# A change to a kernel

A Trainium2 kernel in raw Bass. Each change is traced through the code before it is run; then its result is given, and at the end why.

## The inputs

From the reference program:

~~~python
D_MODEL = 1024
BATCH = 1
SEQ = 256
DEPTH = 2
DEC_BATCH = 8
DEC_SEQ = 8
PAST_LEN = 2048
PAGE_SIZE = 128
BRANCH_W = D_MODEL // 2
H_A = 4
DH_A = BRANCH_W // H_A
H_B = 4
DH_B = BRANCH_W // H_B
H_C = 4
DH_C = BRANCH_W // H_C
W_D = BRANCH_W
CONV_W = 3
N_BRANCH = 4
D_FF = 4 * D_MODEL
CHUNK = 64
ROPE_BASE = 10000.0
LN_EPS = 1e-5
NEG_BIG = -1e30
GATE_CLAMP = 1.0 - 1e-6
ALPHA = (2 * DEPTH) ** 0.25
BETA = (8 * DEPTH) ** -0.25
SPLIT_SIZES = (BRANCH_W,) * 4 + (H_A, H_A) + (BRANCH_W,) * 4 + (BRANCH_W,) * 4 + (BRANCH_W,) * 3
P_IN = 15 * BRANCH_W + 2 * H_A
kernel_name = 'hybrid_mlstm_ret_hgrn2_conv_step'
_drawn_inputs = setup_inputs
def setup_inputs(seed: int = 0) -> dict:
    key = jax.random.key(seed)
    ks = jax.random.split(key, 32)
    f32 = jnp.float32
    nrm = lambda k, s: jax.random.normal(k, s, f32)
    return {
        'x_prompt': nrm(ks[0], (BATCH, SEQ, D_MODEL)),
        'x_sample': nrm(ks[1], (DEC_BATCH, DEC_SEQ, D_MODEL)),
        'state_mlstm_C': 0.5 * nrm(ks[2], (DEPTH, DEC_BATCH, H_A, DH_A, DH_A)),
        'state_mlstm_n': 0.5 * nrm(ks[3], (DEPTH, DEC_BATCH, H_A, DH_A)),
        'state_mlstm_m': 2.0 + nrm(ks[4], (DEPTH, DEC_BATCH, H_A)),
        'state_ret': nrm(ks[5], (DEPTH, DEC_BATCH, H_B, DH_B, DH_B)),
        'state_hgrn': 0.5 * nrm(ks[6], (DEPTH, DEC_BATCH, H_C, DH_C, DH_C)),
        'state_conv': nrm(ks[7], (DEPTH, DEC_BATCH, CONV_W - 1, W_D)),
        'w_in': nrm(ks[8], (DEPTH, D_MODEL, P_IN)) * D_MODEL ** -0.5,
        'b_mlstm_gate': jnp.concatenate([0.1 * nrm(ks[9], (DEPTH, H_A)),
                                         jnp.linspace(3.0, 6.0, H_A, dtype=f32)[None, :] + 0.1 * nrm(ks[10], (DEPTH, H_A))], axis=-1),
        'norm_a': 1.0 + 0.05 * nrm(ks[11], (DEPTH, BRANCH_W)),
        'norm_b': 1.0 + 0.05 * nrm(ks[12], (DEPTH, BRANCH_W)),
        'norm_c': 1.0 + 0.05 * nrm(ks[13], (DEPTH, BRANCH_W)),
        'lb_c': 0.5 * nrm(ks[14], (DEPTH, H_C * DH_C)),
        'conv_w': nrm(ks[15], (DEPTH, CONV_W, W_D)) * CONV_W ** -0.5,
        'w_branch': nrm(ks[16], (DEPTH, N_BRANCH, BRANCH_W, D_MODEL)) * (BRANCH_W ** -0.5 * BETA),
        'w_gate': nrm(ks[17], (DEPTH, D_MODEL, N_BRANCH * D_MODEL)) * D_MODEL ** -0.5,
        'b_gate': 0.1 * nrm(ks[18], (DEPTH, N_BRANCH * D_MODEL)),
        'w_out': nrm(ks[19], (DEPTH, D_MODEL, D_MODEL)) * (D_MODEL ** -0.5 * BETA),
        'ln1_g': 1.0 + 0.05 * nrm(ks[20], (DEPTH, D_MODEL)),
        'ln1_b': 0.02 * nrm(ks[21], (DEPTH, D_MODEL)),
        'ln2_g': 1.0 + 0.05 * nrm(ks[22], (DEPTH, D_MODEL)),
        'ln2_b': 0.02 * nrm(ks[23], (DEPTH, D_MODEL)),
        'w_up': nrm(ks[24], (DEPTH, D_MODEL, D_FF)) * D_MODEL ** -0.5,
        'w_down': nrm(ks[25], (DEPTH, D_FF, D_MODEL)) * (D_FF ** -0.5 * BETA),
    }
def setup_inputs(seed=0):
    import zlib
    import numpy as np
    out = dict(_drawn_inputs(seed))
    spreads = {}
    factors = {'norm_a': 8.0, 'norm_b': 8.0, 'norm_c': 8.0, 'b_gate': 7.052}
    for name, (base, spread) in spreads.items():
        noise = np.random.default_rng([zlib.crc32(name.encode()), seed]).standard_normal(out[name].shape)
        drawn = base * np.exp(spread * noise) if base else spread * noise
        out[name] = __import__('jax').numpy.asarray(drawn.astype(out[name].dtype))
    for name, factor in factors.items():
        out[name] = (out[name] * factor).astype(out[name].dtype)
    return out
~~~

## The kernel

This version passes the check below. Parts that the changes do not touch are left out, as marked.

~~~python
from contextlib import ExitStack
import concourse.bass as bass
from concourse import mybir
ALU = mybir.AluOpType
ACT = mybir.ActivationFunctionType
F32 = mybir.dt.float32
F32R = mybir.dt.float32r
BF16 = mybir.dt.bfloat16
U32 = mybir.dt.uint32
P = 128
DEPTH, SEQ, NB, DS = 2, 256, 8, 8
NS = NB * DS
NQ = 32 // DS
T = SEQ + NS
H = 4
DM = 1024
KD = DM // P
KF = 4 * KD
ALPHA = (2 * DEPTH) ** 0.25
KSCALE = float(P) ** -0.5
EPS = 1e-5
CLAMP = 1.0 - 1e-6
NEG = -1e30
SP4 = 448
TILES = ((0, P), (P, P), (SEQ, NS))
RING = 3
PARTS = 4
BANKS = 3
LEVELS = (4, 8, 16, 32, 64)
PN, PCW, PBG, PLN, PLB = 0, 12, 24, 56, 88
NPAR = 92
def const_layout():
    at, off = {}, 0
    for name, n in (("ident", P), ("perm", P), ("tri", P), ("trib", P), ("diag", P), ("lv4", P), ("lv8", P),
                    ("lv16", P), ("lv32", P), ("lv64", P), ("dtab", H * 320), ("inter", H * NS),
                    ("toend", H * 2), ("seqmask", NB), ("vmask", H * NB), ("cos", T), ("sin", T),
                    ("scan", T), ("sel", H * P)):
        at[name] = (off, n)
        off += n
    return at, off
CONST_AT, NCONST = const_layout()
# ... lines 42 to 45 left out
    def mixed(n):
        for half in range(2):
            for m in range(4):
                s.append(("gate", n, 4 * half + m))
            for m in range(2):
                s.append(("br", n, 4 * half + 2 * m))
# ... lines 52 to 61 left out
SLOTS = slots_of_layer()
NSLOT = len(SLOTS)
IN_COL = {"ifA": 2048, "qA": 0, "kA": 512, "vA": 1024, "oA": 1536, "qB": 2056, "kB": 2568, "vB": 3080, "gB": 3592,
          "qC": 4104, "fC": 4616, "vC": 5128, "gC": 5640, "xD": 6152, "bD": 6664, "cD": 7176}
BRANCH = {"A": 0, "B": 1, "C": 2, "D": 3}
Y_PAIR = {"C": 0, "A": 1, "B": 0, "D": 1}
MIXERS = "CAB"
def tiles_of_layer():
    t = []
    for i, (kind, a, b) in enumerate(SLOTS):
        if kind == "br":
            t += [("br", a, b), ("br", a, b + 1)]
        elif kind != "down" or b == 3:
            t.append((kind, a, b))
        if turns_values(i):
            t.append(("vt", *SLOTS[i - 1][1:]))
    return t
def turns_values(i):
    return i > 0 and SLOTS[i - 1][0] == "in" and SLOTS[i - 1][1][0] == "v"
def sigmoids(tile):
    return tile[0] == "gate" or tile[0] == "in" and tile[1] in ("fC", "qC", "gC", "oA", "gB")
def gates_before(n):
    full, rest = divmod(n, NTILE)
    return 4 * KD * full + sum(t[0] == "gate" for t in LTILES[:rest])
def crossed(i):
    return i > 0 and SLOTS[i][0] == SLOTS[i - 1][0] == "gate"
def frees(tile):
    kind, a, _ = tile
    if kind == "vt":
        return "act"
    return "dve" if kind != "in" or a in ("fC", "qC", "gC", "gB", "xD") else "act"
def hi_engine(c):
    return "dve" if c >= RING and sigmoids(SLOTS[(c - RING) % NSLOT]) else "act"
LTILES = tiles_of_layer()
NTILE = len(LTILES)
def freed(engine, n):
    full, rest = divmod(n, NTILE)
    per = sum(frees(t) == engine for t in LTILES)
    return full * per + sum(frees(t) == engine for t in LTILES[:rest])
def rounded(engine, n):
    return sum(hi_engine(c) == engine for c in range(n))
BEFORE = "before"
PHASES = {
# ... lines 105 to 127 left out
COST = {"c_log": 1, "c_first": 1, "c_level": 2, "c_last": 4, "a_gate": 1, "a_cum": 1, "a_row": 2, "a_exp": 1,
        "a_score": 2, "b_rope": 2, "b_score": 1, "numC": 1, "numA": 2, "a_sq": 1, "numB": 1, "b_mean": 1,
        "finC": 2, "finA": 1, "finB": 1}
def phases(stage, n):
    return PHASES[stage if stage in PHASES else stage + n]
def schedule_of_layer():
    index = {s: i for i, s in enumerate(SLOTS)}
    last = lambda kind: index[("in", kind, H - 1)]
    chain = [("c_log", "C", h, last("fC") + 1) for h in range(2)]
    chain += [("c_first", "C", h, last("qC") + 1) for h in range(H)]
    chain += [("c_level", "C", i, last("gC") + 2) for i in range(len(LEVELS) + 1)] + [("c_last", "C", 0, last("gC") + 1)]
    for h in range(H):
        chain += [("num", "C", h, 0), ("fin", "C", h, 0)]
    chain += [("a_gate", "A", 0, index[("in", "ifA", 0)] + 1), ("a_cum", "A", 0, 0), ("a_row", "A", 0, 0), ("a_exp", "A", 0, 0)]
    for h in range(H):
        chain += [("a_score", "A", h, 0), ("num", "A", h, 0), ("a_sq", "A", h, 0), ("fin", "A", h, 0)]
    for h in range(H):
        chain += [("b_rope", "B", h, last("gB") + 3), ("b_score", "B", h, 0), ("num", "B", h, 0),
                  ("b_mean", "B", h, 0), ("fin", "B", h, last("gB") + 1)]
    before = {index[("gate", "C", 0)]: "C", index[("br", "A", 0)]: "A", index[("br", "B", 0)]: "B"}
    beside = {index[("in", "kA", 0)] + 3 * h - 1: ("mix", "conv", "D", h) for h in range(H)}
    beside.update({index[("gate", "D", h)]: ("mix", "d_split", "D", h) for h in range(2)})
    out, free_at = [], 0
    for i, slot in enumerate(SLOTS):
        if i in before:
            while any(c[1] == before[i] for c in chain):
                out.append(("mix", *chain.pop(0)[:3]))
        out.append(("slot", i))
        while chain and chain[0][3] <= i and free_at <= i:
            stage = chain.pop(0)
            out.append(("mix", *stage[:3]))
            name = stage[0] if stage[0] in COST else stage[0] + stage[1]
            free_at = max(free_at, i) + COST[name]
        if i in beside:
            out.append(beside[i])
    assert not chain
    return out
SCHEDULE = schedule_of_layer()
def phase_counts():
    done = {"pe": 0, "act": 0, "dve": 0}
    chain_done = {e: -1 for e in done}
    at, table = {}, []
    for item in SCHEDULE:
        if item[0] == "slot":
            table.append(None)
            continue
        _, stage, n, h = item
        if n == "D":
            before = [("dve", done["dve"] or -1)]
        else:
            before = list(chain_done.items())
        rows = []
        for j, (engine, refs) in enumerate(phases(stage, n)):
            waits = []
            for ref in refs if isinstance(refs, tuple) and not isinstance(refs[0], str) else (refs,):
                if ref == BEFORE:
                    waits += before
                elif isinstance(ref, int):
                    waits.append((rows[ref][0], rows[ref][2]))
                elif (ref[0], n, h + ref[1], ref[2]) in at:
                    waits.append(at[ref[0], n, h + ref[1], ref[2]])
                else:
                    waits += before
            done[engine] += 1
            rows.append((engine, waits, done[engine]))
            at[stage, n, h, j] = (engine, done[engine])
        if n != "D":
            chain_done = dict(done)
        table.append(rows)
    return table, done
PHASE_TABLE, PHASES_PER_LAYER = phase_counts()
def stages_behind(i):
    found, at = [], None
    for item, rows in zip(SCHEDULE, PHASE_TABLE):
        if item[0] == "slot":
            at = item[1]
        elif at == i:
            found.append((*item[1:], rows))
    return found
def last_tile_of(stage, n, h):
    if n == "D":
        return LTILES.index(("in", "bD", h) if stage == "conv" else ("br", "A", KD - 1))
    name = {"c_log": ("in", "fC", 2 * h + 1), "c_first": ("in", "qC", h), "a_gate": ("in", "ifA", 0),
            "a_score": ("in", "kA", h), "b_rope": ("in", "kB", h), "num": ("vt", "v" + n, h),
            "fin": ("in", {"C": "gC", "A": "oA", "B": "gB"}[n], h)}.get(stage)
    return None if name is None else LTILES.index(name)
def mixer_end(n):
    return max(rows[-1][2] for item, rows in zip(SCHEDULE, PHASE_TABLE)
               if item[0] == "mix" and item[2] == n and item[1] in ("fin", "d_split"))
def tiles_in(i):
    kind, _, b = SLOTS[i]
    return 2 if kind == "br" else int(kind != "down" or b == 3) + turns_values(i)
def slot_of_tile():
    return [i for i in range(NSLOT) for _ in range(tiles_in(i))]
TILE_SLOT = slot_of_tile()
def ends_norm(i):
    return {("out", KD - 1, 0): 0, ("down", KD - 1, 3): 1}.get(SLOTS[i])
def norm_input(i):
    kind, a, b = SLOTS[i]
    if kind == "out":
        return a, 0
    return (a, 1) if kind == "down" and b == 3 else (None, None)
def paired(i):
    return i == 1 or SLOTS[i] in (("out", 1, 0), ("up", 1, 0))
def added_before(q):
    return (2 * KD - 1) * (q // 2) + KD * (q % 2)
def totals_before(q):
    return (2 * KD - 5) * (q // 2) + (KD - 2) * (q % 2)
HALF = KD // 2
TG = T + 2
SHIFT_DVE = 5
SPREADS = 4
WEIGHTS_BEHIND = 2
HEADS_PER_LAYER = 3 * H
def trunk(nc, w, x, cst, par, ifb, st, n0, m0, cb, y_out, sp_out, ss_out, n_out, m_out, c_out):
    with ExitStack() as ctx:
        def sb(name, shape, dt=F32, where=ctx):
            return where.enter_context(nc.sbuf_tensor(name, shape, dt))
        def sem(name):
            return ctx.enter_context(nc.semaphore(name))
        xh = sb("xh", [P, KD, TG], F32R)
        xl = sb("xl", [P, KD, TG], F32R)
        raw = sb("raw", [P, RING, KD, P])
        whi = sb("whi", [P, RING, KD, P], F32R)
        wlo = sb("wlo", [P, RING, KD, P], F32R)
        with ExitStack() as early:
            zc = sb("zc", [P, 4, H, T], F32, early)
            vc = sb("vc", [P, H, 3, P], F32, early)
            za = sb("za", [P, 3, H, T], F32, early)
            va = sb("va", [P, H, 3, P], F32, early)
            ud = sb("ud", [P, H, SEQ + 2 + NB * (DS + 2)], F32, early)
            bd = sb("bd", [P, H, T], F32, early)
            yh = sb("yh", [P, 2, H, T], F32R, early)
            yl = sb("yl", [P, 2, H, T], F32R, early)
            vf = sb("vf", [P, 2, T], F32, early)
            iff_fm = vf[0:2 * H, 0, :]
        ah = sb("ah", [P, KF, T], F32R)
        al = sb("al", [P, KF, T], F32R)
        pt = sb("pt", [P, H, SP4])
        mix = sb("mix", [P, KD, T])
        z12 = mix[:, :, :].rearrange("p (a h) t -> p a h t", a=2)
        gt = zc[:, 2, :, :]
        s0 = sb("s0", [P, 2, NB, P])
        ee = sb("ee", [P, SP4])
        vm = sb("vm", [NS, NQ, P])
        own = sb("own", [NS, NQ])
        same = sb("same", [NS, NQ])
        fade = sb("fade", [NS, H, NQ])
        kt = sb("kt", [P, 3, P])
        vw = sb("vw", [P, 2, P + 1])
        pst = sb("pst", [P, 2, P])
        hh = sb("hh", [P, T])
        sq = sb("sq", [P, T])
        rs = sb("rs", [P, T])
        tt = sb("tt", [P, BANKS, T])
        qw = sb("qw", [P, H, 32 * NB])
        qn = sb("qn", [P, NS])
        seen = sb("seen", [P, P])
        dec = sb("dec", [P, H, NB])
        con = sb("con", [P, NCONST])
        ones = sb("ones", [P, 2, P])
        negb = sb("negb", [P, SP4], BF16)
        idb = sb("idb", [P, P], BF16)
        prm = sb("prm", [P, DEPTH, NPAR])
        oml = sb("oml", [P, DEPTH, H])
        bif = sb("bif", [2 * H, DEPTH])
        n0s = sb("n0s", [P, DEPTH, H, NB])
        nou = sb("nou", [P, H, 1 + NB])
        m0s = sb("m0s", [H, DEPTH, NB])
        cap = sb("cap", [H, SP4])
        top = sb("top", [H, 384])
        mou = sb("mou", [H, 1 + NB])
        cbs = sb("cbs", [P, DEPTH, H, NB, 2])
        cou = sb("cou", [P, H, 1 + NB, 2])
        iff = sb("iff", [P, 3, 2 * H])
        gb = sb("gb", [P, 3, 2 * H])
        af = sb("af", [P, 3, H])
        eps = sb("eps", [P, 1])
        zg = sb("zg", [P, BANKS, 2])
        gps = [ctx.enter_context(nc.psum_tensor(f"gps{i}", [P, 512], F32)) for i in range(BANKS)]
        xp = [ctx.enter_context(nc.psum_tensor(f"xp{i}", [P, 512], F32)) for i in range(5)]
        def c_(name, rows=P):
            off, n = CONST_AT[name]
            return con[0:rows, off:off + n]
        ident = c_("ident")
        first_in, const_in, small_in = sem("first_in"), sem("const_in"), sem("small_in")
        x_in = [sem(f"x_in{i}") for i in range(KD // 2)]
        raw_in = [sem(f"raw_in{i}") for i in range(RING)]
        lo_done, slot_done = sem("lo_done"), sem("slot_done")
        hi_done = {"act": sem("hi_done_act"), "dve": sem("hi_done_dve")}
        tile_free = {"act": sem("tile_free_act"), "dve": sem("tile_free_dve")}
        act_part = sem("act_part")
        dve_part = sem("dve_part")
        mix_done = {e: sem(f"mix_done_{e}") for e in ("pe", "act", "dve")}
        setup_dve, setup_act, setup_lb, setup_pool = sem("setup_dve"), sem("setup_act"), sem("setup_lb"), sem("setup_pool")
        x_hi, x_lo = sem("x_hi"), sem("x_lo")
        pad_zero = sem("pad_zero")
        dve_chain, act_chain = sem("dve_chain"), sem("act_chain")
        gate_ready = sem("gate_ready")
        ln_half, ln_sqsum = sem("ln_half"), sem("ln_sqsum")
        ln_pair, ln_total, ln_added = sem("ln_pair"), sem("ln_total"), sem("ln_added")
        ln_block, ln_seen = sem("ln_block"), sem("ln_seen")
        up_fixed = sem("up_fixed")
        ln_mean, ln_shift, ln_shifted = sem("ln_mean"), sem("ln_shift"), sem("ln_shifted")
        ln_var, ln_rstd, ln_scaled, y_ready = sem("ln_var"), sem("ln_rstd"), sem("ln_scaled"), sem("y_ready")
        s_out, small_out, y_sent = sem("s_out"), sem("small_out"), sem("y_sent")
        s_in = [sem("s_in0"), sem("s_in1")]
        block = ctx.enter_context(nc.Block())
        def q_of(n, h):
            return (za if n == "A" else zc)[:, 0, h, :]
        def k_of(n, h):
            return (za if n == "A" else zc)[:, 1, h, :]
        def v_of(n, h, tile):
            rows = TILES[tile][1]
            return (va if n == "A" else vc)[0:rows, h, tile, :]
        def state_of(n, h):
            return H * MIXERS.index(n) + h if n in MIXERS else None
        def blocks(ap, lo, hi, m):
            return ap[:, :, lo:hi].rearrange("p h (b two m) -> p h b two m", two=2, m=m)
        def per_seq(ap):
            return ap.rearrange("p (b t) -> p b t", t=DS)
        def queries():
            return qw[:, :, :].rearrange("p h (b c) -> p h b c", c=32)[:, :, :, 0:DS]
        def sample_tokens(ap):
            return ap[:, :, SEQ:T].rearrange("p h (b t) -> p h b t", t=DS)
        def sample_u(h):
            return ud[:, h, SEQ + 2:SEQ + 2 + NB * (DS + 2)].rearrange("p (b t) -> p b t", t=DS + 2)
        def follow(eng, layer, waits):
            for e, count in waits:
                count = layer * PHASES_PER_LAYER[e] + max(count, 0)
                if count:
                    eng.wait_ge(mix_done[e], count)
        def around(m):
            return xp[3 + m % 2][:, 0:T]
        def scaled_square(m):
            return xp[1 + m % 2][:, 0:T]
        def spread(m):
            return xp[(3, 4, 0, 1)[m % SPREADS]][:, 0:T]
        inverse = xp[2][:, 0:T]
        total = kt[:, :, :].rearrange("p a c -> p (a c)")[:, 0:T]
        squares_sum = ee[:, 0:T]
        def gain_of(layer, which, m):
            return prm[:, layer, PLN + 16 * which + m:PLN + 16 * which + m + 1]
        def bias_of(layer, which, m):
            return prm[:, layer, PLN + 16 * which + 8 + m:PLN + 16 * which + 9 + m]
        def settled(eng, layer, stage, n, h):
            last = last_tile_of(stage, n, h)
            if last is None:
                return
            n = layer * NTILE + last + 1
            for e in ("act", "dve"):
                if freed(e, n):
                    eng.wait_ge(tile_free[e], freed(e, n))
        @block.sync
        def _(sp):
            sp.dma_start(raw[:, 0, :, :], w[0, 0]).then_inc(raw_in[0], 16)
            for i in range(KD // 2):
                sp.dma_start(mix[:, 2 * i:2 * i + 2, :], x[:, 2 * i:2 * i + 2, :]).then_inc(x_in[i], 16)
            for c in range(1, RING):
                sp.dma_start(raw[:, c, :, :], w[0, c]).then_inc(raw_in[c], 16)
            sp.dma_start(ident, cst[:, 0:P]).then_inc(first_in, 16)
            sp.dma_start(prm[:, :, :], par).then_inc(first_in, 16)
            for layer in range(DEPTH):
                for i in range(NSLOT):
                    c = layer * NSLOT + i + RING
                    if c < DEPTH * NSLOT:
                        sp.wait_ge(lo_done, c - RING + 1)
                        sp.dma_start(raw[:, c % RING, :, :], w[c // NSLOT, c % NSLOT]).then_inc(raw_in[c % RING], 16)
                    if layer == 0 and 1 <= i < 1 + PARTS:
                        part = slice(P + (i - 1) * (NCONST - P) // PARTS, P + i * (NCONST - P) // PARTS)
                        sp.dma_start(con[:, part], cst[:, part]).then_inc(const_in, 16)
                    if layer == 0 and i == 1 + PARTS:
                        sp.dma_start(ee[:, :], cst[:, NCONST:NCONST + SP4]).then_inc(const_in, 16)
                        for dst, src in ((bif[:, :], ifb), (n0s[:, :, :, :], n0), (m0s[:, :, :], m0),
                                         (cbs[:, :, :, :, :], cb)):
                            sp.dma_start(dst, src).then_inc(small_in, 16)
                    if layer == 0 and i in (6, 7):
                        sp.dma_start(s0[:, i - 6, :, :], st[0, i - 6]).then_inc(s_in[i - 6], 16)
                    for stage, n, h, rows in stages_behind(i - 1):
                        if stage == "fin":
                            sp.wait_ge(mix_done["dve"], layer * PHASES_PER_LAYER["dve"] + rows[1][2])
                            j = state_of(n, h)
                            sp.dma_start(ss_out[layer, j], s0[:, j % 2, :, :]).then_inc(s_out, 16)
                            sp.dma_start(sp_out[layer, j], pst[:, j % 2, :]).then_inc(s_out, 16)
                            if n == "A" and h == H - 1:
                                sp.dma_start(n_out[layer], nou[:, :, :]).then_inc(small_out, 16)
                                sp.dma_start(m_out[layer], mou[:, :]).then_inc(small_out, 16)
                        if stage == "conv" and h == H - 1:
                            sp.wait_ge(mix_done["dve"], layer * PHASES_PER_LAYER["dve"] + rows[-1][2])
                            sp.dma_start(c_out[layer], cou[:, :, :, :]).then_inc(small_out, 16)
                    for stage, n, h, _ in stages_behind(i - 2):
                        j = layer * HEADS_PER_LAYER + state_of(n, h) + 2 if stage == "fin" else DEPTH * HEADS_PER_LAYER
                        if j < DEPTH * HEADS_PER_LAYER:
                            sp.wait_ge(s_out, 32 * (j - 1))
                            sp.dma_start(s0[:, j % 2, :, :],
                                         st[j // HEADS_PER_LAYER, j % HEADS_PER_LAYER]).then_inc(s_in[j % 2], 16)
            for m in range(KD):
                sp.wait_ge(y_ready, m + 1)
                sp.dma_start(y_out[:, m, :], mix[:, m, :]).then_inc(y_sent, 16)
            sp.wait_ge(y_sent, 16 * KD)
            sp.wait_ge(s_out, 32 * DEPTH * HEADS_PER_LAYER)
            sp.wait_ge(small_out, 16 * 3 * DEPTH)
        @block.gpsimd
        def _(pool):
            nc.gpsimd.memset(ones[:, 0, :], 1.0)
            nc.gpsimd.memset(ones[:, 1, :], 1.0 / P)
            nc.gpsimd.memset(pt[:, :, :], 0.0)
            nc.gpsimd.memset(qw[:, :, :], 0.0)
            nc.gpsimd.memset(iff[:, :, :], 0.0).then_inc(setup_pool, 1)
            def zero_pads():
                nc.gpsimd.memset(vc[:, :, 2, :], 0.0).then_inc(pad_zero, 1)
                nc.gpsimd.memset(va[:, :, 2, :], 0.0).then_inc(pad_zero, 1)
            zero_pads()
            def shift(q):
                pool.wait_ge(ln_shift, 2 * q + 2)
                pool.wait_ge(ln_seen, KD * (q + 1))
                for m in range(SHIFT_DVE, KD):
                    nc.gpsimd.tensor_tensor(mix[:, m, :], mix[:, m, :], sq[:, :], ALU.add).then_inc(ln_shifted, 1)
            for c in range(DEPTH * NSLOT):
                if c >= RING and ends_norm((c - RING) % NSLOT) == 1:
                    shift(2 * ((c - RING) // NSLOT) + 1)
                    pool.wait_ge(slot_done, c - c % NSLOT)
                    zero_pads()
                pool.wait_ge(hi_done[hi_engine(c)], rounded(hi_engine(c), c + 1))
                nc.gpsimd.tensor_tensor(wlo[:, c % RING, :, :], raw[:, c % RING, :, :],
                                        whi[:, c % RING, :, :].bitcast(F32), ALU.subtract).then_inc(lo_done, 1)
            shift(2 * DEPTH - 1)
        @block.scalar
        def _(act):
            nc.scalar.preload_act_table_set("natural_log_exp_and_others")
            chain = [0]
            def link(ins):
                chain[0] += 1
                ins.then_inc(act_chain, 1)
                act.wait_ge(act_chain, chain[0])
            def split_hi(c):
                if c >= DEPTH * NSLOT or hi_engine(c) != "act":
                    return
                act.wait_ge(raw_in[c % RING], 16 * (c // RING + 1))
                if c >= RING:
                    act.wait_ge(slot_done, c - RING + 1)
                nc.scalar.activation(whi[:, c % RING, :, :], raw[:, c % RING, :, :],
                                     ACT.Copy).then_inc(hi_done["act"], 1)
# ... lines 471 to 569 left out
            def see_block(layer, which, m):
# ... lines 571 to 578 left out
                if which and m == KD - 1:
                    nc.scalar.activation(tt[:, 0, :], mix[:, m, :], ACT.Square).then_inc(ln_seen, 1)
                    return
                if m > 1:
                    act.wait_ge(ln_added, added_before(q) + m - 1)
                nc.scalar.activation(scaled_square(m), around(m), ACT.Square)
                nc.scalar.activation(mix[:, m, :], around(m), ACT.Copy).then_inc(ln_seen, 1)
            def statistics(layer, which):
                q = 2 * layer + which
                act.wait_ge(ln_mean, q + 1)
                nc.scalar.activation(hh[:, :], xp[0][:, 0:T], ACT.Square, scale=1.0 / KD).then_inc(ln_shift, 1)
                nc.scalar.activation(sq[:, :], xp[0][:, 0:T], ACT.Copy, scale=-1.0 / KD).then_inc(ln_shift, 1)
                act.wait_ge(ln_var, q + 1)
                link(nc.scalar.activation(rs[:, :], rs[:, :], ACT.Ln, bias=eps[:, 0:1]))
                nc.scalar.activation(inverse if which else rs[:, :], rs[:, :], ACT.Exp, scale=-0.5).then_inc(ln_rstd, 1)
            def normalize(layer):
                for m in range(KD):
                    act.wait_ge(ln_scaled, KD * layer + m + 1)
                    if layer == DEPTH - 1:
                        nc.scalar.activation(mix[:, m, :], spread(m), ACT.Identity,
                                             bias=bias_of(layer, 1, m)).then_inc(y_ready, 1)
                        continue
                    nc.scalar.activation(xh[:, m, 0:T], spread(m), ACT.Identity,
                                         bias=bias_of(layer, 1, m)).then_inc(x_hi, 1)
                    if m == WEIGHTS_BEHIND:
                        split_hi(layer * NSLOT + NSLOT - 1 + RING)
            split_hi(0)
            for k in range(KD):
                act.wait_ge(x_in[k // 2], 16)
                nc.scalar.activation(xh[:, k, 0:T], mix[:, k, :], ACT.Copy).then_inc(x_hi, 1)
            split_hi(1)
            split_hi(2)
# ... lines 611 to 651 left out
        def _(dve):
            V = nc.vector
            chain = [0]
            def link(ins):
                chain[0] += 1
                ins.then_inc(dve_chain, 1)
                dve.wait_ge(dve_chain, chain[0])
            for k in range(KD):
                dve.wait_ge(x_hi, k + 1)
                V.tensor_tensor(xl[:, k, 0:T], mix[:, k, :], xh[:, k, 0:T].bitcast(F32), ALU.subtract).then_inc(x_lo, 1)
            dve.wait_ge(first_in, 32)
            V.tensor_copy(idb[:, :], ident)
# ... lines 664 to 670 left out
            def split_hi(c):
                if c >= DEPTH * NSLOT or hi_engine(c) != "dve":
                    return
                dve.wait_ge(raw_in[c % RING], 16 * (c // RING + 1))
                dve.wait_ge(slot_done, c - RING + 1) if c >= RING else None
                V.tensor_copy(whi[:, c % RING, :, :], raw[:, c % RING, :, :]).then_inc(hi_done["dve"], 1)
# ... lines 677 to 692 left out
            def evict(layer, i):
# ... lines 694 to 725 left out
                elif kind == "br":
                    if a == "C":
                        V.tensor_tensor(mix[:, b, :], ps, gt[:, b % 4, :], ALU.mult).then_inc(free, 1)
                        return
                    link(V.tensor_tensor(ps, ps, gt[:, b % 4, :], ALU.mult))
                    if a != "B":
                        V.tensor_tensor(mix[:, b, :], ps, mix[:, b, :], ALU.add).then_inc(free, 1)
                        return
                    link(V.tensor_tensor(ps, ps, mix[:, b, :], ALU.add))
                    link(V.tensor_copy(ah[:, b, :], ps))
                    V.tensor_tensor(al[:, b, :], ps, ah[:, b, :].bitcast(F32), ALU.subtract).then_inc(free, 1)
# ... lines 737 to 747 left out
            def spans(m):
                return [(0, SEQ)] + ([(SEQ, T)] if m == DS // 2 else [])
            def distances(m, buf):
                for lo, hi in spans(m):
                    b = blocks(zc[:, 2, :, :], lo, hi, m)
                    z = blocks(z12[:, buf, :, :], lo, hi, m)
                    mid = b[:, :, :, 0, m - 1:m].to_broadcast([P, H, (hi - lo) // (2 * m), m])
                    V.tensor_tensor(z[:, :, :, 0, :], mid, b[:, :, :, 0, :], ALU.subtract)
                    last = V.tensor_tensor(z[:, :, :, 1, :], b[:, :, :, 1, :], mid, ALU.subtract)
                return last
            def apply_qk(m, buf):
                for lo, hi in spans(m):
                    z = blocks(z12[:, buf, :, :], lo, hi, m)
                    q = blocks(zc[:, 0, :, :], lo, hi, m)
                    k = blocks(zc[:, 1, :, :], lo, hi, m)
                    V.tensor_tensor(z[:, :, :, 0, :], z[:, :, :, 0, :], k[:, :, :, 0, :], ALU.mult)
                    last = V.tensor_tensor(z[:, :, :, 1, :], z[:, :, :, 1, :], q[:, :, :, 1, :], ALU.mult)
                return last
# ... lines 766 to 768 left out
                def late(ap, width):
                    if not level:
                        return ap
                    return ap.rearrange("p (b two m) -> p b two m", two=2, m=m)[:, :, 1, :]
# ... lines 773 to 918 left out
                    link(V.tensor_scalar(ys, us[:, :, 0:DS], tap(0), None, ALU.mult))
                    for j in (1, 2):
                        V.scalar_tensor_tensor(out=yp, in0=up[:, j:j + SEQ], scalar=tap(j), in1=yp, op0=ALU.mult, op1=ALU.add)
                        link(V.scalar_tensor_tensor(out=ys, in0=us[:, :, j:j + DS], scalar=tap(j), in1=ys,
                                                    op0=ALU.mult, op1=ALU.add))
                    V.tensor_tensor(bd[:, h, :], y, bd[:, h, :], ALU.mult)
                    V.tensor_copy(cou[:, h, 0, :], up[:, SEQ:SEQ + 2])
                    done(V.tensor_copy(cou[:, h, 1:1 + NB, :], us[:, :, DS:DS + 2]))
                elif stage == "d_split":
                    z = slice(2 * h, 2 * h + 2)
                    link(V.tensor_copy(yh[:, Y_PAIR["D"], z, :], bd[:, z, :]))
                    done(V.tensor_tensor(yl[:, Y_PAIR["D"], z, :], bd[:, z, :], yh[:, Y_PAIR["D"], z, :].bitcast(F32),
                                         ALU.subtract))
            def split_y(n, h, y):
                pair = Y_PAIR[n]
                link(V.tensor_copy(yh[:, pair, h, :], y))
                return V.tensor_tensor(yl[:, pair, h, :], y, yh[:, pair, h, :].bitcast(F32), ALU.subtract)
            def evict_block(layer, which, m, i, ps):
                q = 2 * layer + which
                free = tile_free["dve"]
                mine = mix[:, m, :]
                if which:
                    link(V.tensor_tensor(mine, mine, sq[:, :], ALU.add))
                    link(V.scalar_tensor_tensor(out=mine, in0=mine, scalar=gain_of(layer, 0, m), in1=rs[:, :],
                                                op0=ALU.mult, op1=ALU.mult))
                    link(V.tensor_scalar(mine, mine, bias_of(layer, 0, m), ALPHA, ALU.add, ALU.mult))
                elif m == 0:
                    ends = prm[:, layer, PLN:PLN + 2 * KD].rearrange("p (a m) -> p m a", a=2)
                    link(V.tensor_copy(xh[:, :, T:TG], ends))
                    V.tensor_tensor(xl[:, :, T:TG], ends, xh[:, :, T:TG].bitcast(F32), ALU.subtract)
                if m == 2:
                    center_pair(layer, which)
                if which and m > 1:
                    link(V.tensor_tensor(mine, mine, hh[:, :], ALU.subtract))
                dve.wait_ge(slot_done, layer * NSLOT + TILE_SLOT[i] + 1)
                if not which:
                    link(V.scalar_tensor_tensor(out=ps, in0=xh[:, m, 0:T].bitcast(F32), scalar=ALPHA, in1=ps,
                                                op0=ALU.mult, op1=ALU.add))
                    out = mine if m == 0 else ps
                    ins = V.scalar_tensor_tensor(out=out, in0=xl[:, m, 0:T].bitcast(F32), scalar=ALPHA, in1=ps,
                                                 op0=ALU.mult, op1=ALU.add)
                    if m == 0:
                        ins.then_inc(free, 1)
                    else:
                        link(ins)
                elif m == 0 or m == KD - 1:
                    V.tensor_tensor(mine, mine, ps, ALU.add).then_inc(free, 1)
                elif m == 1:
                    link(V.tensor_tensor(ps, mine, ps, ALU.add))
                if m == 1:
                    V.tensor_tensor(hh[:, :], mix[:, 0, :], ps, ALU.add).then_inc(ln_pair, 1)
                    V.tensor_copy(mine, ps).then_inc(free, 1)
                if m == 2:
                    finish_block(layer, which, 0)
                if m > 1 and not (which and m == KD - 1):
                    dve.wait_ge(ln_added, added_before(q) + m - 1)
                    if which:
                        V.tensor_tensor(around(m), mine, ps, ALU.add).then_inc(free, 1)
                    else:
                        V.tensor_tensor(around(m), ps, hh[:, :], ALU.subtract).then_inc(free, 1)
                if m == 2 or m > 2 and not which:
                    finish_block(layer, which, m - 1)
                if m > 1 and which and m < KD - 1 or not which and m == KD - 1:
                    dve.wait_ge(free, freed("dve", layer * NTILE + i + 1))
                    finish_block(layer, which, m)
            def center_pair(layer, which):
                q = 2 * layer + which
                dve.wait_ge(ln_half, q + 1)
                link(V.tensor_scalar(hh[:, :], xp[0][:, 0:T], 0.5, None, ALU.mult))
                for j in range(2):
                    V.scalar_tensor_tensor(out=around(j), in0=xp[0][:, 0:T], scalar=-0.5, in1=mix[:, j, :],
                                           op0=ALU.mult, op1=ALU.add).then_inc(ln_block, 1)
            def finish_block(layer, which, j):
                q = 2 * layer + which
                dve.wait_ge(ln_seen, KD * q + j + 1)
                if which == 0:
                    V.scalar_tensor_tensor(out=xl[:, j, 0:T], in0=around(j), scalar=gain_of(layer, 0, j),
                                           in1=xh[:, j, 0:T].bitcast(F32), op0=ALU.mult, op1=ALU.subtract).then_inc(x_lo, 1)
                if j == 2:
                    V.tensor_copy(total, around(j)).then_inc(ln_total, 1)
                elif j > 2:
                    dve.wait_ge(ln_total, totals_before(q) + j - 2)
                    V.tensor_tensor(total, total, around(j), ALU.add).then_inc(ln_total, 1)
                if j == 0:
                    V.tensor_copy(squares_sum, scaled_square(j)).then_inc(ln_added, 1)
                else:
                    dve.wait_ge(ln_added, added_before(q) + j)
                    V.tensor_tensor(squares_sum, squares_sum, scaled_square(j), ALU.add).then_inc(ln_added, 1)
            def statistics(layer, which):
                q = 2 * layer + which
                dve.wait_ge(ln_shift, 2 * (q + 1))
                dve.wait_ge(ln_sqsum, q + 1)
                V.scalar_tensor_tensor(out=rs[:, :], in0=xp[1][:, 0:T], scalar=1.0 / DM, in1=hh[:, :],
                                       op0=ALU.mult, op1=ALU.subtract).then_inc(ln_var, 1)
            def normalize(layer):
                for m in range(SHIFT_DVE):
                    last = V.scalar_tensor_tensor(out=mix[:, m, :], in0=xp[0][:, 0:T], scalar=-1.0 / KD, in1=mix[:, m, :],
                                                  op0=ALU.mult, op1=ALU.add)
                link(last)
                dve.wait_ge(ln_rstd, 2 * layer + 2)
                for m in range(KD):
                    if m >= SHIFT_DVE:
                        dve.wait_ge(ln_shifted, (KD - SHIFT_DVE) * layer + m - SHIFT_DVE + 1)
                    if m >= SPREADS:
                        if layer == DEPTH - 1:
                            dve.wait_ge(y_ready, m - SPREADS + 1)
                        else:
                            dve.wait_ge(x_lo, 2 * KD * (layer + 1) + m - SPREADS + 1)
                    V.scalar_tensor_tensor(out=spread(m), in0=inverse, scalar=gain_of(layer, 1, m), in1=mix[:, m, :],
                                           op0=ALU.mult, op1=ALU.mult).then_inc(ln_scaled, 1)
                    if m and layer < DEPTH - 1:
                        low_part(layer, m - 1)
                if layer < DEPTH - 1:
                    low_part(layer, KD - 1)
            def low_part(layer, m):
                dve.wait_ge(x_hi, KD * (layer + 1) + m + 1)
                V.scalar_tensor_tensor(out=xl[:, m, 0:T], in0=spread(m), scalar=bias_of(layer, 1, m),
                                       in1=xh[:, m, 0:T].bitcast(F32), op0=ALU.add, op1=ALU.subtract).then_inc(x_lo, 1)
            act_parts = [0]
            dve.wait_ge(setup_pool, 1)
            for layer in range(DEPTH):
                tile = 0
                for item, rows in zip(SCHEDULE, PHASE_TABLE):
                    if item[0] == "slot":
                        slot_i = item[1]
                        earlier = range(tile - tiles_in(slot_i - 1) if slot_i else 0, tile)
                        if not crossed(slot_i):
                            for i in earlier:
                                evict_second(layer, i)
                        split_hi(layer * NSLOT + slot_i + RING)
                        for _ in range(tiles_in(item[1])):
                            if frees(LTILES[tile]) == "dve" and LTILES[tile][0] != "gate":
                                n_free = freed("dve", layer * NTILE + tile)
                                if n_free:
                                    dve.wait_ge(tile_free["dve"], n_free)
                            if LTILES[tile][0] == "br":
                                gate = LTILES.index(("gate", *LTILES[tile][1:]))
                                dve.wait_ge(gate_ready, gates_before(layer * NTILE + gate + 1))
                            evict(layer, tile)
                            tile += 1
                        if crossed(slot_i):
                            for i in earlier:
                                evict_second(layer, i)
                        if layer == 0 and slot_i == 2 * H - 1:
                            dve.wait_ge(const_in, 16 * (PARTS + 1))
                            dve.wait_ge(small_in, 64)
                            each = c_("vmask", NS).rearrange("p (h b) -> p h b", h=H)
                            V.tensor_tensor(same[:, :], c_("seqmask", NS)[:, 0:NQ], c_("seqmask", NS)[:, NQ:NB], ALU.add)
                            V.tensor_tensor(fade[:, :, :], each[:, :, 0:NQ], each[:, :, NQ:NB], ALU.add)
                            V.tensor_copy(negb[:, :], ee[:, :]).then_inc(setup_dve, 1)
                            dve.wait_ge(setup_dve, 2)
                        if ends_norm(item[1]) is not None:
                            statistics(layer, ends_norm(item[1]))
                        if ends_norm(item[1]) == 1:
                            normalize(layer)
                        continue
                    for k, (engine, before, _) in enumerate(rows):
                        if engine != "dve":
                            continue
                        follow(dve, layer, before)
                        if k == 0:
                            settled(dve, layer, *item[1:])
                        phase(*item[1:], k, layer, lambda ins: ins.then_inc(mix_done["dve"], 1))
        @block.tensor
        def _(pe):
            M = nc.tensor.matmul
            def dense(out, hi, lo, xhi, xlo, start, stop):
                M(out, hi, xhi, start=start, stop=False)
                M(out, hi, xlo, start=False, stop=False)
                return M(out, lo, xhi, start=False, stop=stop)
            def tile_bank(layer, i):
                g = layer * NTILE + i
                if g >= BANKS:
                    e = frees(LTILES[(g - BANKS) % NTILE])
                    pe.wait_ge(tile_free[e], freed(e, g - BANKS + 1))
                return gps[g % BANKS]
            def pair(layer, i, tile):
                c = layer * NSLOT + i
                pe.wait_ge(lo_done, c + 1)
                out = [None, None]
                step = HALF if SLOTS[i][0] == "out" else 1
                width = TG if SLOTS[i][0] == "up" else T
                for k0 in range(0, KD, step):
                    if SLOTS[i][0] == "up" and k0 == KD - 2:
                        block_sums(layer)
                    for j in range(2):
                        if k0 == 0:
                            out[j] = tile_bank(layer, tile - 1 + j)[:, 0:width]
                        hi, lo = whi[:, (c - 1 + j) % RING], wlo[:, (c - 1 + j) % RING]
                        for k in range(k0, k0 + step):
                            if SLOTS[i][0] == "out":
                                summed = LTILES.index(("br", "B", k))
                                pe.wait_ge(tile_free["dve"], freed("dve", layer * NTILE + summed + 1))
                                xhi, xlo = ah[:, k, :], al[:, k, :]
                            else:
                                pe.wait_ge(x_lo, KD * (2 * layer + (i > 1)) + k + 1)
                                xhi, xlo = xh[:, k, 0:width], xl[:, k, 0:width]
                            last = dense(out[j], hi[:, k, :], lo[:, k, :], xhi, xlo, k == 0, k == KD - 1)
                        if k == KD - 1 and j == 0:
                            last.then_inc(slot_done, 1)
                if turns_values(i):
                    last = turn_values(layer, i, tile)
                last.then_inc(slot_done, 1)
            def turn_values(layer, i, tile):
                bank = tile_bank(layer, tile + 1)
                if layer == 0 and i == 1:
                    pe.wait_ge(first_in, 32)
                pe.wait_ge(tile_free["act"], freed("act", layer * NTILE + tile))
                return turn(bank, vf[:, SLOTS[i - 1][2] % 2, :])
# ... lines 1128 to 1170 left out
            def pair_mean(layer, which):
                pe.wait_ge(ln_pair, 2 * layer + which + 1)
                M(xp[0][:, 0:T], ones[:, 1, :], hh[:, :], start=True, stop=True).then_inc(ln_half, 1)
            def block_sums(layer):
                q = 2 * layer
                pe.wait_ge(ln_total, totals_before(q + 1))
                M(xp[0][:, 0:T], ones[:, 1, :], total, start=True, stop=True).then_inc(ln_mean, 1)
                pe.wait_ge(ln_added, added_before(q + 1))
                M(xp[1][:, 0:T], ones[:, 0, :], squares_sum, start=True, stop=True).then_inc(ln_sqsum, 1)
            def last_sums(layer):
                q = 2 * layer + 1
                pe.wait_ge(ln_total, totals_before(q + 1))
                M(xp[0][:, 0:T], ones[:, 1, :], total, start=True, stop=False)
                pe.wait_ge(ln_added, added_before(q + 1))
                M(xp[1][:, 0:T], ones[:, 0, :], squares_sum, start=True, stop=False)
                pe.wait_ge(tile_free["dve"], freed("dve", layer * NTILE + LTILES.index(("down", KD - 1, 3)) + 1))
                M(xp[0][:, 0:T], ones[:, 1, :], mix[:, KD - 1, :], start=False, stop=True).then_inc(ln_mean, 1)
                pe.wait_ge(ln_seen, KD * (q + 1))
                M(xp[1][:, 0:T], ones[:, 0, :], tt[:, 0, :], start=False, stop=True).then_inc(ln_sqsum, 1)
            def turn(out_bank, src):
                for i, (lo, n) in enumerate(TILES):
                    last = nc.tensor.transpose(out_bank[0:n, i * P:(i + 1) * P], src[:, lo:lo + n], ident)
                return last
            def scores(bank, n, h):
                q, k = q_of(n, h), k_of(n, h)
                M(bank[:, 0:256], k[:, 0:P], q[:, 0:SEQ], start=True, stop=False, skip_group_check=True)
                M(bank[:, 256:384], k[:, P:SEQ], q[:, P:SEQ], start=False, stop=False, skip_group_check=True)
                return M(bank[0:NS, 384:SP4], k[:, SEQ:T], q[:, SEQ:T], start=False, stop=True, skip_group_check=True)
            def weigh(bank, lhs, h):
                M(bank[:, 0:256], lhs(0), pt[:, h, 0:256], start=True, stop=False, skip_group_check=True)
                M(bank[:, P:SEQ], lhs(1), pt[:, h, 256:384], start=False, stop=False, skip_group_check=True)
                return M(bank[:, SEQ:T], lhs(2), pt[:, h, 384:SP4], start=False, stop=False, skip_group_check=True)
            def read_states(j, h):
                for r in range(2):
                    for i in range(4):
                        b = 4 * r + i
                        q = qw[:, h, 32 * b - r * DS:32 * (b + 1) - r * DS]
                        last = M(xp[4][32 * i:32 * (i + 1), 0:P], q, s0[:, j % 2, b, :], start=r == 0, stop=r == 1,
                                 tile_position=(0, 32 * i), skip_group_check=True)
                return last
            def add_states():
                pick = ident.rearrange("p (i r t) -> p r i t", i=4, t=DS)[:, 0:2, :, :]
                out = xp[3][:, SEQ:T].rearrange("p (r i t) -> p r i t", r=2, t=DS)
                return M(out, seen[:, :], pick, start=False, stop=True, skip_group_check=True)
# ... lines 1215 to 1321 left out
    def put(name, value, rows=P):
        off, n = CONST_AT[name]
        c[:rows, off:off + n] = np.asarray(value).reshape(rows, n)
# ... lines 1325 to 1363 left out
def kernel(x_prompt, x_sample, state_mlstm_C, state_mlstm_n, state_mlstm_m, state_ret, state_hgrn, state_conv,
# ... lines 1365 to 1373 left out
    for layer in range(DEPTH):
# ... lines 1375 to 1406 left out
    for name, v in (("w", w), ("x", x), ("cst", constants()), ("par", par), ("ifb", ifb), ("st", st), ("n0", n0),
# ... lines 1408 to 1410 left out
        args.append(nc.dram_tensor("in_" + name, v.shape, F32, kind="ExternalInput").ap())
    outs = {"y": (P, KD, T), "sp": (DEPTH, HEADS_PER_LAYER, P, P), "ss": (DEPTH, HEADS_PER_LAYER, P, NB, P),
            "n": (DEPTH, P, H, 1 + NB), "m": (DEPTH, H, 1 + NB), "c": (DEPTH, P, H, 1 + NB, 2)}
    for name, shape in outs.items():
        args.append(nc.dram_tensor("out_" + name, shape, F32, kind="ExternalOutput").ap())
# ... lines 1416 to 1429 left out
~~~

## The check

Each version is built for the chip and then run in the instruction-level simulator with its race detector on. The run must end, and the outputs must be finite and agree with the reference within bounds. A version can fail by a data race, a semaphore race, a deadlock, NaN or inf, wrong values, a read of memory that it has not written, or a refusal by the build. The simulator fills memory that was never written with NaN and refuses most reads of bytes that still belong to an earlier tile.

## Change 1, to the kernel above

~~~diff
--- before.py
+++ after.py
@@ -236,7 +236,8 @@
 HALF = KD // 2
 TG = T + 2
 SHIFT_DVE = 5
-SPREADS = 4
+SPREADS = 3
+EARLY_SHIFTS = 3
 WEIGHTS_BEHIND = 2
 HEADS_PER_LAYER = 3 * H
 def trunk(nc, w, x, cst, par, ifb, st, n0, m0, cb, y_out, sp_out, ss_out, n_out, m_out, c_out):
@@ -362,7 +363,7 @@
         def scaled_square(m):
             return xp[1 + m % 2][:, 0:T]
         def spread(m):
-            return xp[(3, 4, 0, 1)[m % SPREADS]][:, 0:T]
+            return xp[(3, 4, 1)[m % SPREADS]][:, 0:T]
         inverse = xp[2][:, 0:T]
         total = kt[:, :, :].rearrange("p a c -> p (a c)")[:, 0:T]
         squares_sum = ee[:, 0:T]
@@ -1006,19 +1007,26 @@
                     V.tensor_tensor(squares_sum, squares_sum, scaled_square(j), ALU.add).then_inc(ln_added, 1)
             def statistics(layer, which):
                 q = 2 * layer + which
-                dve.wait_ge(ln_shift, 2 * (q + 1))
+                dve.wait_ge(ln_shift, 2 * q + (1 if which else 2))
                 dve.wait_ge(ln_sqsum, q + 1)
                 V.scalar_tensor_tensor(out=rs[:, :], in0=xp[1][:, 0:T], scalar=1.0 / DM, in1=hh[:, :],
                                        op0=ALU.mult, op1=ALU.subtract).then_inc(ln_var, 1)
             def normalize(layer):
-                for m in range(SHIFT_DVE):
-                    last = V.scalar_tensor_tensor(out=mix[:, m, :], in0=xp[0][:, 0:T], scalar=-1.0 / KD, in1=mix[:, m, :],
-                                                  op0=ALU.mult, op1=ALU.add)
-                link(last)
+                shifted_at = {}
+                def shift(m):
+                    chain[0] += 1
+                    shifted_at[m] = chain[0]
+                    V.scalar_tensor_tensor(out=mix[:, m, :], in0=xp[0][:, 0:T], scalar=-1.0 / KD, in1=mix[:, m, :],
+                                           op0=ALU.mult, op1=ALU.add).then_inc(dve_chain, 1)
+                dve.wait_ge(ln_shift, 2 * (2 * layer + 2))
+                for m in range(EARLY_SHIFTS):
+                    shift(m)
                 dve.wait_ge(ln_rstd, 2 * layer + 2)
                 for m in range(KD):
                     if m >= SHIFT_DVE:
                         dve.wait_ge(ln_shifted, (KD - SHIFT_DVE) * layer + m - SHIFT_DVE + 1)
+                    else:
+                        dve.wait_ge(dve_chain, shifted_at[m])
                     if m >= SPREADS:
                         if layer == DEPTH - 1:
                             dve.wait_ge(y_ready, m - SPREADS + 1)
@@ -1028,6 +1036,8 @@
                                            op0=ALU.mult, op1=ALU.mult).then_inc(ln_scaled, 1)
                     if m and layer < DEPTH - 1:
                         low_part(layer, m - 1)
+                    if m and m + EARLY_SHIFTS - 1 < SHIFT_DVE:
+                        shift(m + EARLY_SHIFTS - 1)
                 if layer < DEPTH - 1:
                     low_part(layer, KD - 1)
             def low_part(layer, m):
~~~

### Trace

1. The diff, hunk by hunk.
 - Constants: `SPREADS` goes from 4 to 3, and `EARLY_SHIFTS = 3` is new.
 - `spread(m)`: the banks become xp[3], xp[4], xp[1], and xp[0] leaves the ring.
 - `statistics` on VectorE: the `ln_shift` wait becomes 2q+1 when `which` is 1 and stays 2q+2 otherwise.
 - `normalize` on VectorE: the loop of five shifts ending in `link(last)` goes. A local `shift(m)` increments `dve_chain` and records its count. A wait on `ln_shift` at 2(2·layer+2) comes before three early shifts. The main loop waits on `dve_chain` for m below 5.
 - End of the loop body: shift(m+2) is issued while m is nonzero and m+2 < 5.

2. The shift indices. `SHIFT_DVE` is 5. The early loop issues shifts 0, 1, 2. In the main loop, m=0 issues none because of `if m and`. At m=1, 1+3-1=3, so shift(3). At m=2, shift(4). At m=3, 5 < 5 is false. Each of 0 to 4 is therefore shifted once. The lookup `shifted_at[3]` at m=3 follows the entry made at m=1, and `shifted_at[4]` at m=4 follows m=2. There is no missing key. GpSimd still shifts 5, 6, 7 with `sq`, and no column is shifted twice.

3. The counts on `dve_chain`. Let the count at entry be c. Every earlier `link` waited for its own count, so the semaphore holds c unless omitted code does otherwise. Shifts 0, 1, 2 raise it to c+1, c+2, c+3. The spread at m=0 waits c+1, m=1 waits c+2, m=2 waits c+3. Shifts 3 and 4 give c+4 and c+5, awaited at m=3 and m=4.
 Can c+1 be met by the wrong increment, with three in flight? All three come from VectorE instructions, whose queue the Trainium skill's PSUM page calls strict FIFO. That page speaks of the queue, while the Vector page adds that, apart from unheld cases, the next op starts only after the pipe empties, and that a same-engine read-after-write still needs a semaphore. The semaphore is present here. The increments sit on one engine's successive instructions of equal shape, so shift 0 supplies the first. The printed code leans on this form as well, with `normalize` waiting on individual `ln_shifted` counts of GpSimd. Later `link` calls read the same `chain[0]`, which the closure updated, so their waits stay exact: the next `link` waits c+6.

4. The weakened wait in `statistics`. ScalarE issues `hh` from xp[0] with `.then_inc(ln_shift, 1)`, then `sq` from xp[0] with another. At q=1, two increments belong to q=0, and VectorE now waits for 3. That count is the `hh` Square, the only one of the two results that `rs = xp[1]/DM - hh` reads. Could the third increment come from the `sq` Copy? It follows on the same ScalarE queue, so `hh` counts first. At q=3 the wait is 7, after 6.
 xp[1] is guarded by `ln_sqsum` q+1, on the last PE matmul into it. While VectorE reads xp[1], ScalarE may still read xp[0] for `sq`: different banks, no collision. The writes are to `rs` and `sq`, which are separate tensors. ScalarE's next work on `rs` waits for `ln_var`.

5. First reads of xp[0] by VectorE. `dve.wait_ge(ln_shift, 2 * (2 * layer + 2))` gives 4 in layer 0 and 8 in layer 1, exactly two per norm through q=2·layer+1. Both ScalarE reads of xp[0] have then finished, so there is no two-engine read of that bank. The PE's last write to xp[0] preceded `ln_mean`, which ScalarE awaited. Closed.

6. Late reads of xp[0]. Shifts 3 and 4 now come after spreads 1 and 2. In the old ring spread(2) would have overwritten xp[0]. In the new ring the banks for m=0..7 are 3, 4, 1, 3, 4, 1, 3, 4, so no spread touches it. `inverse` is xp[2], also apart.
 Could PE start layer 1 and write xp[0] before shift(4) reads it? The first pair of layer 1 waits `x_lo` up to KD·2+8=24 at k=7, and that count comes from low_part(7). That follows m=4's wait for shift(4) on VectorE. Any layer 1 mixer matmul stands behind this pair in the in-order PE queue. Closed.

7. Early use of xp[1]. Spread(2) writes xp[1] one trip sooner than before. Its earlier readers and writers in this norm: ScalarE's `scaled_square` blocks and VectorE's reads of them, PE's sum, and VectorE's `rs` read. The rs instruction raised `ln_var`; ScalarE waited for it before the Ln and Exp that raise `ln_rstd`; VectorE awaits `ln_rstd` before any spread. So that read has completed. PE waited for `ln_added` before summing squares, by when the scaled squares had been consumed, and `ln_sqsum` covers the sum itself. xp[3] and xp[4] keep their old first users, m=0 and m=1.

8. Reuse with three banks, layer 0. `x_lo` stands at 8 from the input, plus 8 from the first norm, 16 = 2·KD·(0+1). At m=3 the wait is 17, met by low_part(0), issued at m=1. At m=4 it is 18 from low_part(1), issued at m=2. At m=7 it is 21 from low_part(4), issued at m=5. Each needed low part is earlier in the queue, so VectorE does not wait on itself. Low_part(m) waits `x_hi` 8+m+1, raised by ScalarE after reading spread(m). Both readers of spread(m-3) are therefore done before overwrite.
 ScalarE only needs `ln_scaled` m+1, raised before low_part(m) is reached. Its extra `split_hi` at m=2 waits for a finished last slot and an arrived weight, neither of which depends on the rest of this loop.

9. Layer 1. At m=3, `y_ready` ≥ 1: ScalarE has read spread(0) and written mix[0]. At m=7, `y_ready` ≥ 5 covers spread(4), the previous user of xp[4]. ScalarE reading spread(m) and VectorE writing spread(m+1) or spread(m+2) use different banks of three. ScalarE overwrites mix[m] only after `ln_scaled` 8+m+1, so after spread(m) read it; shift(3) and shift(4) precede spreads 3 and 4 and touch other columns than those being written by ScalarE at that time.

10. Operands and the removed `link(last)`. Each shift has one PSUM input and one SBUF input, as the spread does, so the rule of one tensor input from PSUM holds. The in-place mix update uses identical access patterns for in and out. What else did the removed wait protect? It ordered all five mix writes before the spreads, now done per column, and the xp[0] reads before spread(2), no longer needed. The early shifts read mix[0..2], written by ScalarE's Copy in `see_block`; `finish_block` waited `ln_seen` for those blocks, including 3 and 4. GpSimd's columns 5 to 7 retain `ln_shifted`.

11. Lines partly left out (`see_block`, `phase`, `evict_second`) could hide another use of these banks, but the printed waits around them are unchanged. The riskiest new access is the late read of xp[0] by shift(4), closed by the ring `(3, 4, 1)` and by PE's wait on `x_lo`. No fault was found, so the forecast is a pass.

Verdict before the run: it passes the check (chance of passing: 92 in 100).

### Result

The version passed the check. It also gave the right result on a Trainium2 chip.

## Why change 1 passed

A near version failed with a data race:

~~~text
RaceCondition: Single-core race (core 0)
WRITE(xp0) without proper synchronization with prior op READ(xp0) which is DVE instruction #975, but this WRITE is only synchronized with DVE instructions through #972.
Prior Instruction I-6438 : DVE TensorScalarPtr out=[dt.float32@mix_set+1280:[[2560, 128], [1, 320]]] in=[dt.float32@xp0_set:[[512, 128], [1, 320]], -0.125, dt.float32@mix_set+1280:[[2560, 128], [1, 320]]] op0=AluOpType.mult reverse0=False op1=AluOpType.add reverse1=False apply_transpose=False is_tensor_scalar_addr=False is_scalar_tensor_tensor=True is_tensor_tensor_scan=False negate_second_output=False  update:S[dve_chain]++1
[cut]
~~~

From that version to this one:

~~~diff
--- before.py
+++ after.py
@@ -237,5 +237,5 @@
 TG = T + 2
 SHIFT_DVE = 5
-SPREADS = 4
+SPREADS = 3
 EARLY_SHIFTS = 3
 WEIGHTS_BEHIND = 2
@@ -364,5 +364,5 @@
             return xp[1 + m % 2][:, 0:T]
         def spread(m):
-            return xp[(3, 4, 1, 0)[m % SPREADS]][:, 0:T]
+            return xp[(3, 4, 1)[m % SPREADS]][:, 0:T]
         inverse = xp[2][:, 0:T]
         total = kt[:, :, :].rearrange("p a c -> p (a c)")[:, 0:T]
@@ -1037,5 +1037,5 @@
                     if m and layer < DEPTH - 1:
                         low_part(layer, m - 1)
-                    if EARLY_SHIFTS <= m + EARLY_SHIFTS - 1 < SHIFT_DVE and m:
+                    if m and m + EARLY_SHIFTS - 1 < SHIFT_DVE:
                         shift(m + EARLY_SHIFTS - 1)
                 if layer < DEPTH - 1:
~~~

The change moves shifts 3 and 4, which read `xp[0]`, in among the spreads. In the old kernel `link(last)` waited for all five shifts before any spread, so a spread into `xp[0]` was safe. With that wait gone, what keeps the version right is `return xp[(3, 4, 1)[m % SPREADS]][:, 0:T]`: no spread writes `xp[0]`.

The near version used `(3, 4, 1, 0)` with `SPREADS = 4`, so spread 3 wrote `xp[0]`. It waited only for `shifted_at[3]`, while shift(4) had been issued one trip earlier, at m=2.

The message names a DVE read of `xp0` with `mix_set+1280`. Taken in elements, 1280 = 4·320, column 4, so shift(4), #975. The write was ordered only through #972, which fits shift(3): in layer 0, spread 2 and `low_part` of column 1 lie between them. The writing instruction is cut off; it is likely spread 3.

The deciding rule comes from the message: between two VectorE compute instructions, a write after a read of the same bytes needs a wait or an explicit drain that covers the read. The Trainium skill's Vector page states this need for a read after a write; it does not measure this direction.

The trace in hindsight. The forecast was right. Step 6 decided it: the ring 3, 4, 1 never touches xp[0], and PE's `x_lo` wait of 24 holds off layer 1. The recount agrees: shifts 3 and 4 at m=1 and m=2, `x_lo` 17 at m=3 and 21 at m=7, `ln_shift` 3 and 7 in `statistics`, 4 and 8 in `normalize`. The pass settles, for the checker, step 3's doubt about three increments in flight on `dve_chain`, and step 4's single-increment wait. Steps 10 and 11 leaned partly on the lines left out of `see_block`, `phase` and `evict_second`. The chip run gave the right result; whether the near version would go wrong there is not run.

To carry over. When a block of reads closed by one wait is spread out among later writes, check for each write to the bytes read that its own wait covers the last read issued before it, not only the read of its own index.
